# A change to a kernel

A Trainium2 kernel in raw Bass. Each change is traced through the code before it is run; then its result is given, and at the end why.

## The inputs

From the reference program:

~~~python
D_MODEL = 1024
BATCH = 1
SEQ = 512
DEPTH = 2
GRID_W = 64
CTX_LEN = 256
N_MIXERS = 3
DN_ALPHA = (2 * DEPTH) ** 0.25
DN_BETA = (8 * DEPTH) ** -0.25
LN_EPS = 1e-5
RK_HEAD = 64
RK_HEADS = D_MODEL // RK_HEAD
RK_DECAY_LORA = 64
RK_ICLR_LORA = 64
RK_GATE_LORA = 128
RK_DECAY_SCALE = math.exp(-0.5)
RK_GN_EPS = 64e-5
POOL_WINDOWS = (2, 4, 8, 16)
POOL_GROUP = D_MODEL // len(POOL_WINDOWS)
GDN_HEAD = 128
GDN_HEADS = D_MODEL // GDN_HEAD
GDN_CONV = 4
GDN_CHUNK = 64
GDN_NORM_EPS = 1e-6
GDN_IN = 4 * D_MODEL + 4 * GDN_HEADS
D_FF = 2816
N_EXPERTS = 8
TOP_K = 2
D_FF_EXPERT = 1408
N_RWKV_LAYERS = len(range(0, DEPTH, N_MIXERS))
N_POOL_LAYERS = len(range(1, DEPTH, N_MIXERS))
N_GDN_LAYERS = len(range(2, DEPTH, N_MIXERS))
N_DENSE_LAYERS = len(range(0, DEPTH, 2))
N_MOE_LAYERS = len(range(1, DEPTH, 2))
DEPTH_2 = 1
HEAD_DIM = 64
MIX_WIDTH = D_MODEL
WIDTH_A = MIX_WIDTH // 2
WIDTH_B = MIX_WIDTH - WIDTH_A
N_HEADS_A = WIDTH_A // HEAD_DIM
CONV_WIDTH = 3
def setup_inputs(seed=0):
    out = dict(first_inputs(seed))
    for name, value in second_inputs(seed + 1).items():
        if name != "x":
            out[name + "_2"] = value
    return out
def setup_inputs(seed=0):
    import zlib
    import numpy as np
    out = dict(_drawn_inputs(seed))
    spreads = {}
    factors = {'ctx': 5.675,
     'c_ctx': 5.844,
     'rk_w1': 3.408,
     'rk_w2': 3.507,
     'rk_k_k': 6.218,
     'rk_lnx_g': 3.09,
     'rk_lnx_b': 8.0,
     'moe_router_b': 5.662,
     'norm1_g_2': 3.198,
     'q_norm_a_2': 8.0,
     'k_norm_a_2': 8.0,
     'q_norm_b_2': 8.0,
     'k_norm_b_2': 8.0,
     'lambda_q1_2': 3.799,
     'lambda_k1_2': 3.555,
     'lambda_q2_2': 4.277,
     'lambda_k2_2': 3.64,
     'conv_b_2': 5.056}
    for name, (base, spread) in spreads.items():
        noise = np.random.default_rng([zlib.crc32(name.encode()), seed]).standard_normal(out[name].shape)
        drawn = base * np.exp(spread * noise) if base else spread * noise
        out[name] = jnp.asarray(drawn.astype(out[name].dtype))
    for name, factor in factors.items():
        out[name] = (out[name] * factor).astype(out[name].dtype)
    return out
~~~

## The kernel

This version passes the check below. Parts that the changes do not touch are left out, as marked.

~~~python
from contextlib import ExitStack
import numpy as np
from concourse import mybir
from concourse.bass import AP, IndirectOffsetOnAxis, ds
F32 = mybir.dt.float32
I32 = mybir.dt.int32
F32R = mybir.dt.float32r
ALU = mybir.AluOpType
ACT = mybir.ActivationFunctionType
AX = mybir.AxisListType.X
P = 128
D = 1024
KT = D // P
# ... lines 14 to 19 left out
FT = FF // P
NE = 8
FE = 1408
ET = FE // P
TT = SEQ // P
# ... lines 25 to 27 left out
ALPHA = float((2 * 2) ** 0.25)
# ... lines 29 to 59 left out
    def __init__(self, sem, names, first=0):
        self.sem, self.names, self.next, self.first = sem, list(names), 0, first
        assert len(set(self.names)) == len(self.names)
    def at(self, name, it=0):
        return it * len(self.names) + self.names.index(name) + (1 + self.first)
# ... lines 65 to 68 left out
    def did(self, name):
        assert self.names[self.next % len(self.names)] == name, (name, self.names[self.next % len(self.names)])
        self.next += 1
        return self.sem, 1
# ... lines 73 to 95 left out
class Split:
# ... lines 97 to 104 left out
    def rest(self, dve, s, trip):
        dve.wait_ge(self.ring.rounded[s], self.ring.splits[s] + trip + 1)
        w = self.ring.buf[s][:, 0:self.width]
        self.nc.vector.tensor_tensor(self.lo[s], w, self.hi[s].bitcast(F32), ALU.subtract).then_inc(self.ring.split[s], 1)
# ... lines 109 to 131 left out
class Stream:
    EARLY, HALF = 9, FT // 2
    def __init__(self, kernel, ctx, name, up=FT):
        self.nc, self.ring, self.name, self.UP = kernel.nc, kernel.ring, name, up
        self.hi, self.lo = ([ctx.enter_context(self.nc.sbuf_tensor(f"sb_{q}_{name}{i}", [P, 2 * KT * P], F32R)) for i in range(2)]
                            for q in ("hi", "lo"))
        self.w_hi, self.w_lo, self.half, self.x_hi, self.x_lo = (
            kernel.sem(f"{name}_{q}") for q in ("weights_leading", "weights_rest", "half_used", "hidden_leading", "hidden_rest"))
# ... lines 140 to 146 left out
        n, at, width = self.where(item)
        before = item - 2
# ... lines 149 to 156 left out
    def rest(self, dve, item):
        n, at, width = self.where(item)
        dve.wait_ge(self.w_hi, item + 1)
        self.nc.vector.tensor_tensor(self.lo[item % 2][:, 0:width], self.ring.buf[n % SLOTS][:, at:at + width],
                                     self.hi[item % 2][:, 0:width].bitcast(F32), ALU.subtract).then_inc(self.w_lo, 1)
    def up(self, pe, ps, n, hi, lo, entered=None):
# ... lines 163 to 198 left out
class Entry:
    def __init__(self, kernel, ctx, name, src, own, gamma, beta, layer, scale, shift, SQ, R, H, HH=None, HL=None):
        self.k, self.nc, self.src, self.own, self.SQ, self.R, self.H, self.HH, self.HL = kernel, kernel.nc, src, own, SQ, R, H, HH, HL
# ... lines 202 to 210 left out
        self.dve_m = kernel.marks(name + "_dve", (["s01", "s23", "s03"] + [f"c{k}" for k in range(KT)] if center else
                                                  ["q7", "q6", "s67", "q5", "s57"]) + ["by"] + ["scaled"] * center + ["plus", "rec"]
                                  + [x for k in range(KT + 2) for x in [f"n{k}"] * (k < KT) + [f"h{k - 2}"] * (k >= 2 and k % 2 == 0)]
                                   * (HH is not None))
# ... lines 215 to 218 left out
    def tensor(self, pe, idle=None):
        ps, src, SQ, mean = self.k.ps, self.src, self.SQ, self.k.con("mean")
        if self.center:
            for x, part in enumerate((src[:, 6, :], src[:, 7, :], SQ[:, 2, :], SQ[:, 0, :])):
                if x == 2:
                    pe.wait_ge(self.pool_m.sem, self.pool_m.at("s45"))
                if x == 3:
                    pe.wait_ge(self.dve_m.sem, self.dve_m.at("s03"))
                last = pe.matmul(ps[:, 6, :], mean, part, start=(x == 0), stop=(x == 3))
            last.then_inc(*self.pe_m.did("mean"))
        for k in self.squares:
            pe.wait_ge(self.act_m.sem, self.act_m.at(f"q{k}"))
            last = self.k.quarter_sums(pe, SQ[:, k, :], k == 0, k == KT - 1)
            self.k.keep_warm(pe, 0, 1, P)
        if not self.center:
            pe.wait_ge(self.dve_m.sem, self.dve_m.at("s57"))
            last = self.k.quarter_sums(pe, SQ[:, 7, :], False, True)
        last.then_inc(*self.pe_m.did("var"))
        self.k.keep_warm(pe, 0, 2)
        pe.wait_ge(self.dve_m.sem, self.dve_m.at("rec"))
        self.k.quarter_spread(pe, self.R).then_inc(*self.pe_m.did("wide"))
        self.k.keep_warm(pe, 0, idle or 5)
    def scalar_sums(self, act, weights):
        S, dve_m, act_m = self.nc.scalar, self.dve_m, self.act_m
# ... lines 243 to 251 left out
    def scalar(self, act, weights, ahead=None):
        S, dve_m, act_m = self.nc.scalar, self.dve_m, self.act_m
# ... lines 254 to 268 left out
        V, SQ, R, src, own, dve_m, act_m, ps = (self.nc.vector, self.SQ, self.R, self.src, self.own, self.dve_m, self.act_m, self.k.ps)
# ... lines 270 to 297 left out
    def vector(self, dve, weights):
        V, src, own, dve_m, act_m = self.nc.vector, self.src, self.own, self.dve_m, self.act_m
        self.vector_sums(dve, weights)
        def whole(k):
            if k % 2:
                dve.wait_ge(act_m.sem, act_m.at(f"h{k}"))
            else:
                dve.wait_ge(self.k.s_hi, self.k.parted + k + 1)
                V.tensor_scalar(self.H[:, k, :], own[:, k, :], self.cols[:, 0, k:k + 1], self.cols[:, 1, k:k + 1], ALU.mult,
                                ALU.add).then_inc(*dve_m.did(f"h{k}"))
                dve.wait_ge(dve_m.sem, dve_m.at(f"h{k}"))
            V.tensor_tensor(self.HL[:, k, :], self.H[:, k, :], self.HH[:, k, :].bitcast(F32), ALU.subtract).then_inc(self.k.s_lo, 1)
        for k in range(KT + 2):
            if k < KT:
                V.tensor_tensor(self.k.quarters(own[:, k, :]), self.k.quarters(src[:, k, :]), self.k.factor(), ALU.mult).then_inc(*dve_m.did(f"n{k}"))
            if k >= 2:
                whole(k - 2)
class Norm:
    def __init__(self, kernel, src, gamma, beta, layer, scale, shift, SQ, R):
        self.k, self.nc, self.src, self.gamma, self.beta, self.SQ, self.R = kernel, kernel.nc, src, gamma, beta, SQ, R
        self.layer, self.scale, self.shift = layer, scale, shift
        tiles = range(KT)
        self.pe_m, self.act_m, self.dve_m, self.pool_m = (Marks(sem, names, at) for sem, names, at in zip(kernel.norm_sems, (
            ["mean", "var", "wide"], [f"q{k}" for k in tiles] + ["root"] + [f"x{k}" for k in tiles],
            ["s01", "s23", "s03"] + [f"c{k}" for k in tiles] + ["rec"] + [f"n{k}" for k in tiles] + [f"h{k}" for k in tiles],
            ["s45"]), kernel.normed))
# ... lines 324 to 327 left out
    def tensor(self, pe, idle):
        ps, src, SQ, mean = self.k.ps, self.src, self.SQ, self.k.con("mean")
        for x, part in enumerate((src[:, 6, :], src[:, 7, :], SQ[:, 2, :], SQ[:, 0, :])):
            if x == 2:
                pe.wait_ge(self.pool_m.sem, self.pool_m.at("s45"))
            if x == 3:
                pe.wait_ge(self.dve_m.sem, self.dve_m.at("s03"))
            last = pe.matmul(ps[:, 6, :], mean, part, start=(x == 0), stop=(x == 3))
        last.then_inc(*self.pe_m.did("mean"))
        for k in range(KT):
            pe.wait_ge(self.act_m.sem, self.act_m.at(f"q{k}"))
            last = self.k.quarter_sums(pe, SQ[:, k, :], k == 0, k == KT - 1)
            self.k.keep_warm(pe, 0, 1, P)
        last.then_inc(*self.pe_m.did("var"))
        self.k.keep_warm(pe, 0, 2)
        pe.wait_ge(self.dve_m.sem, self.dve_m.at("rec"))
        self.k.quarter_spread(pe, self.R).then_inc(*self.pe_m.did("wide"))
        self.k.keep_warm(pe, 0, idle)
    def scalar(self, act, weights):
        S, src, dve_m, act_m = self.nc.scalar, self.src, self.dve_m, self.act_m
# ... lines 348 to 356 stand in the diff
                         scale=self.gamma[:, k:k + 1]).then_inc(*act_m.did(f"x{k}"))
    def vector(self, dve, weights):
        V, src, SQ, R, ps, dve_m, act_m = self.nc.vector, self.src, self.SQ, self.R, self.k.ps, self.dve_m, self.act_m
        for a, b in ((0, 1), (2, 3)):
            V.tensor_tensor(SQ[:, a // 2, :], src[:, a, :], src[:, b, :], ALU.add).then_inc(*dve_m.did(f"s{a}{b}"))
        dve.wait_ge(dve_m.sem, dve_m.at("s23"))
        V.tensor_tensor(SQ[:, 0, :], SQ[:, 0, :], SQ[:, 1, :], ALU.add).then_inc(*dve_m.did("s03"))
        dve.wait_ge(self.pe_m.sem, self.pe_m.at("mean"))
        for k in range(KT):
            V.tensor_tensor(src[:, k, :], src[:, k, :], ps[:, 6, :], ALU.subtract).then_inc(*dve_m.did(f"c{k}"))
        weights()
        dve.wait_ge(act_m.sem, act_m.at("root"))
        V.reciprocal(R[:, 0:P], R[:, 0:P]).then_inc(*dve_m.did("rec"))
        dve.wait_ge(self.pe_m.sem, self.pe_m.at("wide"))
        for k in range(KT):
            V.tensor_tensor(self.k.quarters(src[:, k, :]), self.k.quarters(src[:, k, :]), self.k.factor(), ALU.mult).then_inc(*dve_m.did(f"n{k}"))
        mod = self.k.mod
        for k in range(KT):
            dve.wait_ge(act_m.sem, act_m.at(f"x{k}"))
            V.tensor_scalar(self.k.H[:, k, :], self.k.X[:, k, :], mod[:, self.layer, self.scale + k, 0:1],
                            mod[:, self.layer, self.shift + k, 0:1], ALU.mult, ALU.add).then_inc(*dve_m.did(f"h{k}"))
# ... lines 378 to 394 left out
def project(pe, ring, ps, n, m_tiles, k_tiles, moving, width=BANK, between=None):
# ... lines 396 to 405 left out
class Kernel:
# ... lines 407 to 410 left out
    def sb(self, ctx, name, *shape):
        return ctx.enter_context(self.nc.sbuf_tensor("sb_" + name, [P, *shape], F32))
    def right(self, ctx, name):
        return ctx.enter_context(self.nc.sbuf_tensor("sb_" + name, [P, KT, SEQ], F32, side="right"))
    def before(self, name, *shape):
        with self.nc.sbuf_tensor(f"sb_{name}", [P, *shape], F32) as early:
            pass
        return early
    def shared(self, ctx, name, *shape):
        with self.nc.sbuf_tensor(f"sb_{name}", [P, *shape], F32) as whole:
            pass
        return whole, ctx.enter_context(self.nc.sbuf_tensor(f"sb_{name}_rest", [P, *shape], F32R))
    def marks(self, name, names, first=0):
        return Marks(self.sem(name), names, first)
    def sem(self, name):
        sem = self.nc.alloc_semaphore(name=name)
        self.held.append(sem)
        return sem
# ... lines 429 to 435 left out
    def con(self, name, i=0, n=P):
        a = CONST[name][0] + i
        return self.cst[:, a:a + n] if a < KEPT else self.masks[:, a - KEPT:a - KEPT + n]
    def keep_warm(self, pe, bank, products, width=BANK):
        for _ in range(products):
            pe.matmul(self.ps[:, bank, 0:width], self.con("ones"), self.cst[:, 0:width], start=True, stop=True)
# ... lines 442 to 462 left out
            self.mod = self.sb(ctx, "mod", 3, 48, 2)
            self.tiny = self.sb(ctx, "tiny", 8)
            self.cs = self.sb(ctx, "c_silu", 3, KT, 2)
            self.ps = ctx.enter_context(nc.psum_tensor("ps", [P, 8, BANK], F32))
# ... lines 467 to 486 left out
    def rwkv(self):
        YG = xr = self.B0
        with ExitStack() as mix:
# ... lines 490 to 493 left out
            with ExitStack() as parts:
                XKL, XVL, XVH, SPARE = (parts.enter_context(self.nc.sbuf_tensor(f"sb_{n}", [P, KT, TOK], F32R))
# ... lines 496 to 502 left out
    def opening(self, h, xx, xk, xv, xr, TW, TA, TG, s_wr, KV1, s_kst, XKL, XVL, XVH, SPARE):
        nc, A, ring, ps, mod = self.nc, self.A, self.ring, self.ps, self.mod
        S, V, G = nc.scalar, nc.vector, nc.gpsimd
# ... lines 506 to 509 left out
        s_in = [self.sem(f"open_w_in{i}") for i in range(NADA)]
        s_x, s_lw, s_hd, s_ha = self.sem("x_in"), self.sem("lora_in"), self.sem("h_dve"), self.sem("h_act")
        s_shd, s_shp = self.sem("shift_dve"), self.sem("shift_pool")
        dve_m = self.marks("mix_dve", [f"{q}{k}" for q in ("xa",) for k in range(KT)] + ["xg"]
                           + [f"{q}{k}" for q in ("xk", "xv") for k in range(KT)] + ["xr"])
# ... lines 515 to 527 left out
        with ExitStack() as st:
# ... lines 529 to 531 left out
            XH, XL, whole = (XKH, XVH), (XKL, XVL), (xk, xv)
# ... lines 533 to 545 left out
            with nc.Block() as block:
# ... lines 547 to 659 left out
                def _(act):
# ... lines 661 to 678 left out
                    def weights(c):
                        act.wait_ge(s_in[c], 32)
                        if c >= 3:
                            act.wait_ge(s_kd, c - 2)
                            act.wait_ge(s_vd, c - 2)
                        S.activation(w_hi[c % 3], raw[c % 3], ACT.Copy).then_inc(s_wh, 1)
# ... lines 685 to 723 left out
                def _(pool):
# ... lines 725 to 735 left out
                    for k in range(4, KT):
                        to, back = (CTX + GRID_W, CTX) if k < 6 else (CTX, CTX + GRID_W)
# ... lines 738 to 779 left out
                    def weights(c):
                        dve.wait_ge(s_wh, c + 1)
                        V.tensor_tensor(w_lo[c % 3], raw[c % 3], w_hi[c % 3].bitcast(F32), ALU.subtract).then_inc(s_wl, 1)
# ... lines 783 to 843 left out
    def pairs(self, TW, TA, TG, YG, xr, s_wr, s_kst):
        nc, A, ring, ps = self.nc, self.A, self.ring, self.ps
        V, S, G = nc.vector, nc.scalar, nc.gpsimd
# ... lines 847 to 963 left out
        with ExitStack() as st:
# ... lines 965 to 996 left out
            with nc.Block() as block:
# ... lines 998 to 1131 left out
                def _(pe):
# ... lines 1133 to 1196 left out
                    for kind, p, x in plan:
# ... lines 1198 to 1229 left out
                        def at(d):
                            return slice(chunk_at(n, d), chunk_at(n, d) + CH)
# ... lines 1232 to 1316 left out
                        elif head == "Y":
# ... lines 1318 to 1320 left out
                            for d in range(2):
                                to = d * CH
# ... lines 1323 to 1331 left out
                def _(act):
# ... lines 1333 to 1405 left out
                    for kind, p, x in plan:
# ... lines 1407 to 1445 left out
                        elif head == "Y":
# ... lines 1447 to 1449 left out
                            to, step = chunk_at(n, 0) - CTX, SEQ + chunk_at(n, 1) - chunk_at(n, 0)
# ... lines 1451 to 1540 left out
    def residual(self, name, src, n, m_tiles, k_tiles, moving, layer, gate, alpha, load_x=None, parts=False):
        with ExitStack() as st:
            split = None
            if parts:
                split = Split(self.nc, st, self.ring, name, m_tiles * k_tiles * P)
                split.whole = [moving(k) for k in range(k_tiles)]
                split.x_hi, split.x_lo = (st.enter_context(self.nc.sbuf_tensor(f"sb_{name}_{q}", [P, k_tiles, SEQ], F32R))
                                          for q in ("xh", "xl"))
            self.residual_block(name, src, n, m_tiles, k_tiles, moving, layer, gate, alpha, load_x, split)
        if parts:
            self.parted += k_tiles
            split.end(n)
        else:
            self.ring.end(n)
    def residual_block(self, name, src, n, m_tiles, k_tiles, moving, layer, gate, alpha, load_x, split):
        nc, ring, ps, X = self.nc, self.ring, self.ps, self.X
        T = X if alpha is None else self.T
        V = nc.vector
# ... lines 1559 to 1620 left out
    def norm(self, name, src, gamma, beta, layer, scale, shift):
        with ExitStack() as st:
            SQ, R = self.sb(st, name + "sq", KT, SEQ), self.sb(st, name + "r", SEQ)
            whole = Norm(self, src, gamma, beta, layer, scale, shift, SQ, R)
# ... lines 1625 to 1639 left out
    def ffn(self):
        nc, A, ring, ps, H, X, mod = self.nc, self.A, self.ring, self.ps, self.H, self.X, self.mod
        S, V = nc.scalar, nc.vector
# ... lines 1643 to 1646 left out
        NB, UP = 24, 16
# ... lines 1648 to 1651 left out
        with ExitStack() as st:
            HID, REST = self.shared(st, "hid", FT, SEQ)
            G, ACC = self.sb(st, "silu", SLOTS, SEQ), self.sb(st, "ada_acc", 2, BANK)
            AW = [H[:, 4 * i:4 * i + 4, :].rearrange("p k n -> p (k n)") for i in range(2)]
            def ada_load(sp, j):
                for half in range(2):
                    if j:
                        sp.wait_ge(s_ada, KT * (j - 1) + 4 * half + 4)
                    sp.dma_start(AW[half], A["w_ada"][NB + 2 * j + half]).then_inc(s_aw[half], 16)
# ... lines 1661 to 1700 left out
            def whole(k):
                return HID[:, k, :]
            with nc.Block() as block:
                @block.sync
                def _(sp):
                    for s, trip, c in steps(FT + KT):
# ... lines 1707 to 1710 left out
                            sp.dma_start(ring.buf[s][:, 0:FT * P], A["w_ffn2"][c - FT]).then_inc(ring.loaded[s], 16)
                        if c == 6:
# ... lines 1713 to 1720 stand in the diff
                    with pool.Fori(0, ITEMS + 2) as i:
                        pool.dma_start(self.A["x_rows"][ds(i * P, P), :], self.A["zeros"][:, 0:D]).then_inc(s_zero, 16)
# ... lines 1723 to 1726 left out
                def _(pe):
                    enter.tensor(pe)
                    for c in range(FT):
                        flow.up(pe, ps, c, lambda k: HH[:, k, :], lambda k: HL[:, k, :], (self.s_lo, self.parted))
                        if 5 <= c < 5 + UP:
# ... lines 1732 to 1738 left out
                def _(act):
                    enter.scalar(act, lambda: flow.leading(act, 0), lambda: flow.leading(act, 1))
                    for s, trip, c in steps(FT):
# ... lines 1742 to 1745 left out
                        if c == 12:
                            act.wait_ge(enter.act_m.sem, enter.act_m.at(f"x{KT - 1}"))
                            S.activation(X[:, :, :], X[:, :, :], ACT.Copy, scale=ALPHA).then_inc(s_scaled, 1)
# ... lines 1749 to 1758 left out
                def _(dve):
                    enter.vector(dve, lambda: flow.rest(dve, 0))
                    for s, trip, c in steps(FT):
# ... lines 1762 to 1769 left out
                        V.tensor_tensor(whole(c), G[:, s, :], ps[:, 2 * s + 1, :], ALU.mult).then_inc(ring.drained[s], 1)
# ... lines 1771 to 1796 left out
        self.T = self.right(self.t, "t_again")
    def pool(self):
        nc, ring, ps, X, T = self.nc, self.ring, self.ps, self.X, self.T
        V, S = nc.vector, nc.scalar
        R, WIDE = SEQ // GRID_W, GRID_W + 2 * PADW
# ... lines 1802 to 1805 left out
        s_w, s_pe, s_a, s_zero = (self.sem(f"pool_{q}") for q in ("w", "done", "scaled", "edges"))
        s_made, s_tok, s_rows = (self.sem(f"pool_{q}") for q in ("matrix", "by_token", "rows_copied"))
        dve_m = self.marks("pool_dve", [f"n{k}" for k in order] + [x for g in narrow for x in
                                                                  [f"s{g}.{i}" for i in range(g + 1)] + [f"mean{g}", f"pooled{g}"]] + ["gps"])
        act_m = self.marks("pool_act", [f"h{k}" for k in order] + [f"x{k}" for k in order])
        Q, MADE = self.B0, 11
        with ExitStack() as st:
# ... lines 1813 to 1822 left out
            with nc.Block() as block:
# ... lines 1824 to 1827 left out
                def _(pool):
# ... lines 1829 to 1831 left out
                    G = nc.gpsimd
                    for at in (0, PADW + GRID_W):
                        G.memset(eye[0][:, :, at:at + PADW], 0.0).then_inc(s_made, 1)
                    G.tensor_scalar(eye[0][:, :, inside], grid(self.con("id")), 1.0, None, ALU.mult).then_inc(s_made, 1)
# ... lines 1836 to 1847 left out
                            G.tensor_tensor(MAT[:, i - 2, :], MAT[:, i - 2, :], self.con("id"), ALU.subtract).then_inc(s_made, 1)
# ... lines 1849 to 1898 left out
                def _(dve):
                    def mine(name):
                        dve.wait_ge(dve_m.sem, dve_m.at(name))
# ... lines 1902 to 1929 left out
                    V.tensor_tensor(gps[:, :], self.col("pscale", 0, 8), self.mod[:, 1, 16:24, 0], ALU.mult).then_inc(
                        *dve_m.did("gps"))
                    mine("gps")
                    for x, m in enumerate(order):
                        dve.wait_ge(s_a, x + 1)
                        dve.wait_ge(s_pe, x + 1)
                        V.scalar_tensor_tensor(out=T[:, m, :], in0=ps[:, m, :], scalar=gps[:, m:m + 1], in1=T[:, m, :],
                                               op0=ALU.mult, op1=ALU.add)
    def moe(self):
        with ExitStack() as st:
            self.row_at = st.enter_context(self.nc.sbuf_tensor("sb_row_at", [P, TT, 2], I32))
            self.items = st.enter_context(self.nc.sbuf_tensor("sb_items", [P, ITEMS + 2], I32))
            self.gates = self.sb(st, "gates", TT, 2)
            self.experts()
            self.collect()
        self.norm("ln11", self.T, self.col("lng", 24, 8), self.col("lnb", 24, 8), 1, 8, 0)
    def token_rows(self, buf, t):
        return buf[:, 2 * t:2 * t + 2, :].rearrange("p a n -> p (a n)")
    def experts(self):
        nc, A, ring, ps, H = self.nc, self.A, self.ring, self.ps, self.H
        HT, EXTRA = self.T, ITEMS - NE
        s_rc, s_l, s_pre, s_tr, s_ht, s_spread = (self.sem(q) for q in (
            "router_in", "logits", "prefix", "h_turned", "h_rows", "rows_spread"))
        route = self.marks("router_dve", ["number", "flat", "lg", "gt", "eq", "eqlow", "beats", "rank", "first", "sel", "second", "max", "shift",
                                          "pre", "cnt", "pick", "gtc", "nt", "excl", "start", "fixed", "end", "total", "ge",
# ... lines 1955 to 1961 stand in the diff
        assert ROUND % SLOTS == 0 and KT * 2 * HCOL == SLOT and ET * YCOL == SLOT
        HTB = (3, 4, 3)
# ... lines 1964 to 1970 left out
        def trip_marks(name, names):
            return self.marks(name, names, len(names))
# ... lines 1973 to 1976 left out
        dve_m = trip_marks("moe_dve", [f"hid{c}" for c in range(5)] + ["t0", "hid5", "hid6", "t1", "hid7", "t2", "x0", "x1"])
# ... lines 1978 to 1980 left out
        with ExitStack() as st:
# ... lines 1982 to 1984 left out
            G, HR = self.sb(st, "esilu", 2, HCOL), self.sb(st, "hid_rows", FE)
            YO = self.sb(st, "y_rows_out", D)
            (XH, XL), (HH, HL) = parted("x_feat", KT, P), parted("hid_feat", 12, P)
            with nc.sbuf_tensor("sb_moe_w_first", [P, SLOT], F32):
                SQ = self.before("moe_squares", KT + 1, SEQ)
            WH, WL = parted("moe_w", SLOTS, SLOT)
            whole = Norm(self, self.T, self.col("lng", 16, 8), self.col("lnb", 16, 8), 1, 32, 24, SQ[:, 0:KT, :], SQ[:, KT, :])
            raw = [*ring.buf, *(t[:, :, :].rearrange("p k n -> p (k n)")[:, 0:SLOT] for t in (self.B0, self.H, self.T))]
            L = self.sb(st, "logit", TT, NE)
# ... lines 1994 to 2000 left out
            rw, rb, low = self.sb(st, "rw", KT * NE), self.sb(st, "rb", NE), G[:, 1, 0:NE * NE]
# ... lines 2002 to 2004 left out
            flat = HR[:, 2 * P:2 * P + SEQ]
# ... lines 2006 to 2012 left out
            with nc.Block() as block:
# ... lines 2014 to 2016 left out
                def _(sp):
# ... lines 2018 to 2026 left out
                    sp.dma_start(rw[:, :], A["w_router"]).then_inc(s_rc, 16)
# ... lines 2028 to 2045 left out
                    sp.wait_ge(route.sem, route.at("items"))
# ... lines 2047 to 2055 left out
                def _(pe):
                    def turn_x(half):
                        for k in range(4):
                            at = (4 * half + k) * P
                            last = pe.transpose(ps[:, XB[half], k * P:(k + 1) * P], XI[:, at:at + P], self.con("id"))
                        return last
                    def turn_hidden(b, i):
                        pe.wait_ge(dve_m.sem, dve_m.at(f"hid{min(UP - 1, ((4 * b + 4) * P - 1) // HCOL)}", i))
                        for k in range(4 * b, min(4 * b + 4, ET)):
                            last = pe.transpose(ps[:, HTB[b], (k % 4) * P:(k % 4 + 1) * P], HR[:, k * P:(k + 1) * P],
                                                self.con("id"))
                        last.then_inc(*pe_m.did(f"t{b}"))
                    def three(out, x_hi, x_lo, w_hi, w_lo, first, end):
# ... lines 2069 to 2081 stand in the diff
                            n = 2 * t + g
                            if n >= 4:
                                pe.wait_ge(s_ht, n - 3)
                            for k in range(4):
# ... lines 2086 to 2097 stand in the diff
                            last = pe.matmul(ps[:, 7, t * NE:(t + 1) * NE], before[:, :] if u == t else self.con("ones"),
                                             sel[:, u, :], start=(u == 0), stop=(u == t))
                    for u in range(TT):
                        last = pe.matmul(ps[:, 7, TT * NE:(TT + 1) * NE], self.con("ones"), sel[:, u, :],
                                         start=(u == 0), stop=(u == TT - 1))
                    last.then_inc(s_pre, 1)
                    self.keep_warm(pe, 4, 2)
                    pe.wait_ge(s_ht, 8)
                    pe.wait_ge(route.sem, route.at("pick"))
                    for half in range(2):
                        for k in range(4):
                            for t in range(TT):
                                last = pe.matmul(ps[:, XB[half], k * P:(k + 1) * P], HT[:, 2 * t + half, k * P:(k + 1) * P],
# ... lines 2111 to 2113 left out
                    pe.wait_ge(route.sem, route.at("items"))
                    n = count(pe)
                    pe.wait_ge(s_first_t, 2)
                    with pe.Fori(0, n) as i:
                        for c in range(ROUND):
                            s, at = slot_at(c, i)
                            pe.wait_ge(parts[s], at + RAW // SLOTS + 1)
                            if c < UP:
                                if c == 0:
                                    pe.wait_ge(dve_m.sem, dve_m.at("x1", i - 1))
                                if c < 2:
                                    pe.wait_ge(dve_m.sem, dve_m.at(f"hid{UP - 2 + c}", i - 1))
# ... lines 2126 to 2134 left out
                            else:
# ... lines 2136 to 2140 left out
                                for k in range(ET):
                                    if j == 0 and k == 8:
                                        turn_hidden(2, i)
                                        pe.wait_ge(s_x, i * 16 + 16)
                                        for half in range(2):
                                            turn_x(half).then_inc(*pe_m.did(f"x{half}"))
# ... lines 2147 to 2153 left out
                def _(act):
# ... lines 2155 to 2172 left out
                    for half in range(2):
                        act.wait_ge(s_picked, half + 1)
                        S.activation(XH[:, 4 * half:4 * half + 4, :], ps[:, XB[half], :].rearrange("p (k n) -> p k n", n=P),
                                     ACT.Copy).then_inc(s_first_hi, 1)
                    act.wait_ge(route.sem, route.at("items"))
                    n = count(act)
                    with act.Fori(0, n) as i:
                        def turned(b):
# ... lines 2181 to 2192 left out
                        for half in range(2):
                            act.wait_ge(pe_m.sem, pe_m.at(f"x{half}", i))
                            S.activation(XH[:, 4 * half:4 * half + 4, :], ps[:, XB[half], :].rearrange("p (k n) -> p k n", n=P),
                                         ACT.Copy).then_inc(*act_m.did(f"x{half}"))
# ... lines 2197 to 2204 left out
                def _(dve):
# ... lines 2206 to 2208 left out
                    def rest(c, i, between=None):
                        s, at = slot_at(c, i)
                        dve.wait_ge(rounded[s], at + 1)
                        if between is not None:
                            rest_of(c, i, slice(0, SLOT // 2))
                            between()
                        rest_of(c, i, slice(SLOT // 2 if between is not None else 0, SLOT)).then_inc(parts[s], 1)
                    def x_rest(half):
                        b = ps[:, XB[half], :].rearrange("p (k n) -> p k n", n=P)
                        return V.tensor_tensor(XL[:, 4 * half:4 * half + 4, :], b, XH[:, 4 * half:4 * half + 4, :].bitcast(F32),
                                               ALU.subtract)
                    def mine(name):
# ... lines 2221 to 2233 stand in the diff
                    own = L[:, :, :].unsqueeze(3).broadcast_to(full)
                    V.tensor_tensor(cmp[:, :, :, :], other, own, ALU.is_gt).then_inc(*did("gt"))
                    V.tensor_tensor(eq[:, :, :, :], other, own, ALU.is_equal).then_inc(*did("eq"))
                    mine("eq")
                    tie = low[:, :].rearrange("p (a b) -> p a b", b=NE).unsqueeze(1).broadcast_to(full)
                    V.tensor_tensor(eq[:, :, :, :], eq[:, :, :, :], tie, ALU.mult).then_inc(*did("eqlow"))
                    mine("eqlow")
                    V.tensor_tensor(cmp[:, :, :, :], cmp[:, :, :, :], eq[:, :, :, :], ALU.add).then_inc(*did("beats"))
                    mine("beats")
                    V.tensor_reduce(rank[:, :, :], cmp[:, :, :, :], AX, ALU.add).then_inc(*did("rank"))
                    mine("rank")
                    V.tensor_scalar(first[:, :, :], rank[:, :, :], 0.5, None, ALU.is_lt).then_inc(*did("first"))
                    V.tensor_scalar(sel[:, :, :], rank[:, :, :], 1.5, None, ALU.is_lt).then_inc(*did("sel"))
                    mine("sel")
                    V.tensor_tensor(second[:, :, :], sel[:, :, :], first[:, :, :], ALU.subtract).then_inc(*did("second"))
                    V.tensor_reduce(mx[:, :, 0:1], L[:, :, :], AX, ALU.max).then_inc(*did("max"))
# ... lines 2250 to 2255 stand in the diff
                    mine("pre")
                    for t in range(TT):
                        last = V.tensor_scalar(pick[:, t, :], number, row[:, t, 0:1], sel[:, t, 0:1], ALU.is_equal, ALU.mult)
                    last.then_inc(*did("pick"))
                    mine("cnt")
                    V.tensor_tensor(c3[:, :, :], cnt[:, :].unsqueeze(2).broadcast_to([P, NE, 3]),
                                    steps[:, 1:4].unsqueeze(1).broadcast_to([P, NE, 3]), ALU.is_gt).then_inc(*did("gtc"))
                    mine("gtc")
                    V.tensor_reduce(nt[:, :], c3[:, :, :], AX, ALU.add).then_inc(*did("nt"))
                    mine("nt")
# ... lines 2266 to 2304 left out
                    V.tensor_copy(self.row_at[:, :, :], rowf[:, :, :]).then_inc(*did("rows"))
# ... lines 2306 to 2322 left out
                    V.tensor_reduce(self.gates[:, :, 1:2], tmp2[:, :, :], AX, ALU.add).then_inc(*did("gates"))
                    n = count(dve)
                    with dve.Fori(0, n) as i:
                        def turned(b):
# ... lines 2327 to 2340 left out
                        for half in range(2):
                            dve.wait_ge(act_m.sem, act_m.at(f"x{half}", i))
                            x_rest(half).then_inc(*dve_m.did(f"x{half}"))
# ... lines 2344 to 2346 left out
                def _(pool):
# ... lines 2348 to 2352 left out
                    pool.wait_ge(route.sem, route.at("rows"))
                    pool.wait_ge(s_ht, 8)
                    for t in range(TT):
                        for c in range(2):
                            nc.gpsimd.indirect_dma_start(
                                A["x_rows"], IndirectOffsetOnAxis(ap=self.row_at[:, t, c:c + 1], axis=0),
                                self.token_rows(HT, t), None).then_inc(s_spread, 16)
# ... lines 2360 to 2369 left out
                        pool.sem_inc(*pool_m.did("y_written"))
    def collect(self):
        nc, A, ps, T, X = self.nc, self.A, self.ps, self.T, self.X
# ... lines 2373 to 2380 stand in the diff
                for t in range(TT):
# ... lines 2382 to 2419 stand in the diff
        with ExitStack() as st:
            NORM = self.before("qkv_squares", KT + 1, SEQ)
            QK = self.sb(st, "qk", 16, SEQ)
# ... lines 2423 to 2428 left out
        self.residual("wout", A["w_out"], 4, 2, KT, lambda k: self.B0[:, k, :], 2, 16, None, parts=True)
# ... lines 2430 to 2432 left out
    def qkv(self, QK, VV, lam, NORM, s_g):
        nc, A, ring, ps, H = self.nc, self.A, self.ring, self.ps, self.H
        V, S = nc.vector, nc.scalar
# ... lines 2436 to 2438 left out
        lam_d, lam_p, lam_a = self.marks("lam_dve", ["prod", "sub", "lam"]), self.sem("lam_pe"), self.sem("lam_act")
# ... lines 2440 to 2443 left out
        with nc.sbuf_tensor("sb_qkv_hh", [P, KT, SEQ], F32R, side="right") as HH:
            with nc.sbuf_tensor("sb_qkv_hl", [P, KT, SEQ], F32R, side="right") as HL:
                pass
        self.T, self.B0 = self.right(self.t, "t_more"), self.right(self.b, "b0_more")
        with ExitStack() as st:
            SQ, R = H, self.sb(st, "qk_r", SEQ)
# ... lines 2450 to 2454 left out
            with nc.Block() as block:
# ... lines 2456 to 2476 left out
                def _(pe):
# ... lines 2478 to 2481 left out
                    def values(c, tiles):
                        half = c % 2
# ... lines 2484 to 2604 left out
    def heads(self, QK, VV, lam, O, s_g):
        nc, ps = self.nc, self.ps
        V, S, G = nc.vector, nc.scalar, nc.gpsimd
# ... lines 2608 to 2634 left out
                                   (dve_names, "scale", tile_at(n, WIDE_A)), (dve_names, "oa", tile_at(n, OUT_A)),
# ... lines 2636 to 2640 left out
        pe_m, act_m, dve_m = self.marks("at_pe", pe_names), self.marks("at_act", act_names), self.marks("at_dve", dve_names)
        pool_m = self.marks("at_pool", [f"q{t}.{kind}" for t in range(TT) for kind in (1, 0)])
        s_gain = self.sem("gain_scaled")
        with ExitStack() as st:
# ... lines 2645 to 2647 left out
            flat = self.H[:, :, :].rearrange("p k n -> p (k n)")
# ... lines 2649 to 2849 left out
        nc, A, ring, ps, X, H, mod = self.nc, self.A, self.ring, self.ps, self.X, self.H, self.mod
        V, S = nc.vector, nc.scalar
# ... lines 2852 to 3100 left out
~~~

## The check

Each version is built for the chip and then run in the instruction-level simulator with its race detector on. The run must end, and the outputs must be finite and agree with the reference within bounds. A version can fail by a data race, a semaphore race, a deadlock, NaN or inf, wrong values, a read of memory that it has not written, or a refusal by the build. The simulator fills memory that was never written with NaN and refuses most reads of bytes that still belong to an earlier tile.

## Change 1, to the kernel above

~~~diff
--- before.py
+++ after.py
@@ -348,9 +348,9 @@
         for k in range(KT):
             act.wait_ge(dve_m.sem, dve_m.at(f"c{k}"))
             S.activation(self.SQ[:, k, :], src[:, k, :], ACT.Square).then_inc(*act_m.did(f"q{k}"))
-        weights()
         act.wait_ge(self.pe_m.sem, self.pe_m.at("var"))
         S.activation(self.R[:, 0:P], self.k.ps[:, 7, 0:P], ACT.Sqrt, bias=self.k.tiny[:, 0:1]).then_inc(*act_m.did("root"))
+        weights()
         for k in range(KT):
             act.wait_ge(dve_m.sem, dve_m.at(f"n{k}"))
             S.activation(self.k.X[:, k, :], src[:, k, :], ACT.Identity, bias=self.beta[:, k:k + 1],
@@ -1713,8 +1713,9 @@
                             sp.wait_ge(self.s_lo, self.parted + KT)
                         if 6 <= c < 6 + UP:
                             ada_load(sp, c - 6)
-                        if c >= FT:
-                            ada_load(sp, UP + c - FT)
+                        if c > FT:
+                            ada_load(sp, UP + c - FT - 1)
+                    ada_load(sp, NB - 1)
                 @block.gpsimd
                 def _(pool):
                     enter.pool()
@@ -1955,7 +1956,7 @@
                                           "past", "of", "held", "capped", "items", "later", "later128", "base", "over", "row", "jump",
                                           "moved", "ra0", "ra1", "rb0", "rb1", "rows",
                                           "num", "den", "rec", "gate", "ga0", "ga1", "gb0", "gates"])
-        s_exp, s_number, s_lt = self.sem("router_exp"), self.sem("row_numbers"), self.sem("logits_turned")
+        s_exp, s_number = self.sem("router_exp"), self.sem("row_numbers")
         V, S = nc.vector, nc.scalar
         UP, DOWN = FE // HCOL, D // YCOL
         ROUND = UP + DOWN
@@ -2069,13 +2070,15 @@
                         pe.matmul(out, x_lo, w_hi, start=first, stop=False)
                         pe.matmul(out, x_hi, w_lo, start=False, stop=False)
                         return pe.matmul(out, x_hi, w_hi, start=False, stop=end)
-                    whole.tensor(pe, 2)
+                    whole.tensor(pe, 8)
                     pe.wait_ge(s_rc, 80)
                     pe.matmul(ps[:, 6, 0:P], self.con("ones"), before[:, :], start=True, stop=True).then_inc(s_number, 1)
-                    self.keep_warm(pe, 0, 3)
                     for k in range(KT):
                         pe.wait_ge(whole.dve_m.sem, whole.dve_m.at(f"h{k}"))
-                        last = pe.matmul(ps[0:NE, 4, :], rw[:, k * NE:(k + 1) * NE], H[:, k, :], start=(k == 0), stop=(k == KT - 1))
+                        for g in range(4):
+                            last = pe.matmul(ps[32 * g:32 * g + NE, 4, 0:P].rearrange("p (a n) -> p a n", n=32), rw[:, k * NE:(k + 1) * NE],
+                                             H[:, k, :].rearrange("p (a g n) -> p a g n", g=4, n=32)[:, :, g, :],
+                                             start=(k == 0), stop=(k == KT - 1))
                     last.then_inc(s_l, 1)
                     for t in range(TT):
                         for g in range(2):
@@ -2086,12 +2089,6 @@
                                 last = pe.transpose(ps[:, n % 4, k * P:(k + 1) * P], H[:, 4 * g + k, t * P:(t + 1) * P],
                                                     self.con("id"))
                             last.then_inc(s_tr, 1)
-                            if n == 1:
-                                pe.wait_ge(route.sem, route.at("flat"))
-                                for u in range(TT):
-                                    last = pe.matmul(ps[:, 6, u * NE:(u + 1) * NE], flat[0:NE, u * P:(u + 1) * P],
-                                                     self.con("id")[0:NE, 0:NE], start=True, stop=True)
-                                last.then_inc(s_lt, 1)
                     pe.wait_ge(route.sem, route.at("sel"))
                     for t in range(TT):
                         for u in range(t + 1):
@@ -2221,13 +2218,13 @@
                         dve.wait_ge(route.sem, route.at(name))
                     did = route.did
                     full = [P, TT, NE, NE]
-                    whole.vector(dve, lambda: rest(0, 0))
+                    whole.vector(dve, lambda: None)
                     dve.wait_ge(s_number, 1)
                     V.tensor_copy(number, ps[:, 6, 0:P]).then_inc(*did("number"))
                     dve.wait_ge(s_l, 1)
-                    V.tensor_copy(flat[0:NE, :], ps[0:NE, 4, :]).then_inc(*did("flat"))
-                    dve.wait_ge(s_lt, 1)
-                    V.tensor_tensor(L[:, :, :], ps[:, 6, 0:TT * NE].rearrange("p (t e) -> p t e", e=NE),
+                    V.transpose(flat[:, 0:P], ps[:, 4, 0:P]).then_inc(*did("flat"))
+                    mine("flat")
+                    V.tensor_tensor(L[:, :, :], flat[:, 0:P].rearrange("p (t n) -> p t n", n=32)[:, :, 0:NE],
                                     rb[:, :].unsqueeze(1).broadcast_to([P, TT, NE]), ALU.add).then_inc(*did("lg"))
                     mine("lg")
                     other = L[:, :, :].unsqueeze(2).broadcast_to(full)
@@ -2250,6 +2247,7 @@
                     mine("max")
                     V.tensor_tensor(Z[:, :, :], L[:, :, :], mx[:, :, 0:1].broadcast_to([P, TT, NE]),
                                     ALU.subtract).then_inc(*did("shift"))
+                    rest(0, 0)
                     dve.wait_ge(s_pre, 1)
                     V.tensor_copy(row[:, :, :], ps[:, 7, 0:TT * NE].rearrange("p (t e) -> p t e", e=NE)).then_inc(*did("pre"))
                     V.tensor_copy(cnt[:, :], ps[:, 7, TT * NE:(TT + 1) * NE]).then_inc(*did("cnt"))
@@ -2373,8 +2371,8 @@
         V, S = nc.vector, nc.scalar
         YA, YB = self.B0, self.H
         s_in = [self.sem(f"moe_back{t}") for t in range(TT)]
-        s_t, s_pe, s_left = self.sem("moe_T"), self.sem("moe_turned"), self.sem("first_bank_read")
-        dve_m = self.marks("collect_dve", [f"{q}{t}" for t in range(TT) for q in ("a", "b")])
+        s_act, s_pe, s_dve = self.sem("moe_T_then_gated"), self.sem("moe_turned"), self.sem("summed_then_first_bank_read")
+        s_first = [self.sem(f"first_choice_back{t}") for t in range(TT)]
         with nc.Block() as block:
             @block.gpsimd
             def _(pool):
@@ -2382,38 +2380,49 @@
                     for c, buf in enumerate((YA, YB)):
                         nc.gpsimd.indirect_dma_start(
                             self.token_rows(buf, t), None, A["y_rows"],
-                            IndirectOffsetOnAxis(ap=self.row_at[:, t, c:c + 1], axis=0)).then_inc(s_in[t], 16)
+                            IndirectOffsetOnAxis(ap=self.row_at[:, t, c:c + 1], axis=0)).then_inc((s_first, s_in)[c][t], 16)
             @block.scalar
             def _(act):
-                S.activation(T[:, :, :], X[:, :, :], ACT.Copy, scale=ALPHA).then_inc(s_t, 1)
+                S.activation(T[:, :, :], X[:, :, :], ACT.Copy, scale=ALPHA).then_inc(s_act, 1)
+                for t in range(TT):
+                    ya = self.token_rows(YA, t)
+                    act.wait_ge(s_first[t], 16)
+                    S.activation(ya, ya, ACT.Copy, scale=self.gates[:, t, 0:1]).then_inc(s_act, 1)
             @block.tensor
             def _(pe):
                 self.keep_warm(pe, 7, 8)
                 for t in range(TT):
-                    pe.wait_ge(dve_m.sem, dve_m.at(f"b{t}"))
+                    pe.wait_ge(s_dve, t + 1)
                     for m in range(KT):
-                        last = pe.transpose(ps[:, m, t * P:(t + 1) * P], YA[:, 2 * t + m // 4, (m % 4) * P:(m % 4 + 1) * P],
+                        at = (m % 2 * 2 + t % 2) * P
+                        last = pe.transpose(ps[:, 4 * (t // 2) + m // 2, at:at + P], YA[:, 2 * t + m // 4, (m % 4) * P:(m % 4 + 1) * P],
                                             self.con("id"))
-                        if t == TT - 1:
+                        if t % 2:
                             last.then_inc(s_pe, 1)
-                pe.wait_ge(s_left, 1)
+                pe.wait_ge(s_dve, TT + 1)
                 self.keep_warm(pe, 0, 4)
             @block.vector
             def _(dve):
+                def residual(half, tiles):
+                    to = slice(half * TT // 2 * P, (half + 1) * TT // 2 * P)
+                    for m in tiles:
+                        dve.wait_ge(s_pe, half * KT + (m | 1) + 1)
+                        turned = ps[:, 4 * half + m // 2, m % 2 * 2 * P:(m % 2 + 1) * 2 * P]
+                        last = V.scalar_tensor_tensor(out=T[:, m, to], in0=turned, scalar=self.mod[:, 1, 40 + m, 0:1],
+                                                      in1=T[:, m, to], op0=ALU.mult, op1=ALU.add)
+                        if half and m == 0:
+                            last.then_inc(s_dve, 1)
                 for t in range(TT):
                     ya, yb = self.token_rows(YA, t), self.token_rows(YB, t)
-                    dve.wait_ge(s_in[t], 32)
-                    V.tensor_scalar(ya, ya, self.gates[:, t, 0:1], None, ALU.mult).then_inc(*dve_m.did(f"a{t}"))
-                    dve.wait_ge(dve_m.sem, dve_m.at(f"a{t}"))
+                    dve.wait_ge(s_in[t], 16)
+                    dve.wait_ge(s_act, t + 2)
                     V.scalar_tensor_tensor(out=ya, in0=yb, scalar=self.gates[:, t, 1:2], in1=ya,
-                                           op0=ALU.mult, op1=ALU.add).then_inc(*dve_m.did(f"b{t}"))
-                dve.wait_ge(s_t, 1)
-                for m in range(KT):
-                    dve.wait_ge(s_pe, m + 1)
-                    last = V.scalar_tensor_tensor(out=T[:, m, :], in0=ps[:, m, :], scalar=self.mod[:, 1, 40 + m, 0:1],
-                                                  in1=T[:, m, :], op0=ALU.mult, op1=ALU.add)
-                    if m == 0:
-                        last.then_inc(s_left, 1)
+                                           op0=ALU.mult, op1=ALU.add).then_inc(s_dve, 1)
+                    if t == TT // 2:
+                        dve.wait_ge(s_act, 1)
+                        residual(0, range(KT // 2))
+                residual(0, range(KT // 2, KT))
+                residual(1, range(KT))
     def attention(self):
         nc, A, ring, ps, X, T, H, mod = self.nc, self.A, self.ring, self.ps, self.X, self.T, self.H, self.mod
         V, S = nc.vector, nc.scalar
~~~

### Trace

1. Hunks in order.
   - `Norm.scalar`: `weights()` moves from before the `var` wait to after `root`.
   - FFN sync queue: ada items 16..23 shift by one trip, and the last goes after the loop (buffers `AW` in `H`, semaphores `s_ada`, `s_aw`).
   - Router semaphores: `s_lt` goes.
   - Router on PE: warm-up becomes 8. Logits go to bank 4 as four quadrant groups, and the turn through bank 6 is removed.
   - Router on DVE: `rest(0, 0)` moves after `shift`. `V.transpose` fills `flat[:, 0:P]`, and `L` reads it.
   - `collect`: `s_first[t]` is split from `s_in[t]`, ACT scales `ya`, the PSUM layout goes by token half, and `s_act`, `s_pe`, `s_dve` carry the order.

2. Can moving `weights()` close a cycle? In `Norm.vector`, the `c{k}` are issued before DVE's `weights()`. ACT needs those for `q{k}`, PE needs the squares for `var`, and ACT then runs `root` followed by its weights. When DVE waits on rounded weights, it has already issued all that `root` depends on. DVE's own `root` wait comes earlier. No edge points back.

3. Does ACT's weight write hit the squares? `sb_moe_w_first` reserves SLOT = 8·2·176 = 2816 floats, 11264 bytes, below `SQ`. `SQ` and `R` begin after that, so a write of the first leading slot misses both. A later write is no worse for `SQ`. `rest(0, 0)` also moves later. The printed PE code first asks for `parts` inside its Fori, and DVE reaches `rest` without needing that loop.

4. Ada loads, with FT = 22, UP = 16, NB = 24. Trips 6..21 issue j = 0..15. Before, trips 22..29 issued 16..23. Now trip 22 issues none, trips 23..29 issue 16..22, and `ada_load(sp, NB - 1)` issues 23. Every j appears once, in order, and each reuse still waits `KT * (j - 1) + 4 * half + 4`.

5. Could the delay deadlock? Item 16 now follows the weight load of trip 23. That load needs an older ring slot, used before trip 22's products, so a product waiting on item 16 does not block it while the ring holds at least two slots. The same holds one trip on for j = 17..22, and item 23 follows the last load. The consumer lines are left out, but the one-trip slack fits the ring.

6. Router matmul at k = 0, g = 3. The output is partitions 96..103, bank 4, columns 0..127 viewed as [8, 4, 32]. The stationary operand is [128, 8]. The moving view picks token a·128 + 96 + n, shape [128, 4, 32], so shapes agree. Start partitions 0/32/64/96 are legal column tiles.

7. Do four groups open at once in bank 4 clear each other? Each has `start=(k == 0)`. The Trainium skill's PSUM page says a first matmul clears its bank only on the quadrants it writes, and groups in different quadrants of one bank are independent. Each g has its own quadrant, so the sums over k survive.

8. The transpose reads all 128 partitions, while the logits fill 8 of each 32. Who wrote partitions 8..31? `ps` is one kernel-long tensor, and `pool()` reads `ps[:, m, :]` for every m, with bank 4 in full among them, so that bank held finite products on every partition. Printed PE work since then in this block goes to banks 0, 6 and 7, and `quarter_spread` to banks 2..5 on every partition. The stale rows become columns 8..31 of each block, and `[:, :, 0:NE]` drops them. They are neither unwritten nor consumed.

9. Layout. The VectorE page describes the DVE transpose as independently transposed 32×32 blocks, so input (32g+e, 32a+n) lands at (32g+n, 32a+e). `L[p, t, e]` reads column 32t+e at p = 32g+n, which is token 128t+p. This matches the old meaning. One PSUM input and an SBUF output are legal for DVE.

10. Ordering around it. `s_l` follows the last matmul at k = 7. PE then writes banks 0..3. Its next bank-4 write, `keep_warm(pe, 4, 2)`, follows the `sel` wait, which is after `flat`. `mine("flat")` protects the same-engine read. The mark list still has number, flat, lg in order. `rb` is covered because `s_number` follows PE's `s_rc` wait. `flat` now spans all partitions of HR columns 256..383. The lines placing its neighbours are left out, though the old version already wrote columns 256..767 on eight partitions.

11. `collect`, ACT against DVE. `s_act` is 1 after `T`, then t+2 after `ya` of t. ACT waits for its own gather, `s_first[t]` = 16. DVE waits `s_in[t]` = 16 for `yb` and `s_act` at 2, 3, 4, 5. ACT alone increments it on a FIFO queue, so no different increment can meet the wait. A pointer scale is a permitted ACTIVATE operand, and `gates` was written in the previous block.

12. Bank map. For t = 0, m = 5: bank 2, column 256. For t = 1, m = 5: bank 2, column 384. DVE for half 0, m = 5 reads bank 2, columns 256..511, and updates tokens 0..255. For t = 2, m = 0: bank 4, column 0. For t = 3, m = 7: bank 7, column 384. Both halves tile eight banks exactly.

13. Does DVE read a bank PE still fills? `s_pe` rises only for odd t, reaching 8 then 16. For half 0, m = 0, the wait is (0|1)+1 = 2, so tile 1 in the same bank is also finished. For half 1, m = 6, it is 8+7+1 = 16. During `residual(0, ...)`, PE writes banks 4..7 only. Each bank is complete before its reader.

14. Progress. DVE increments to 3 at t = 2, then waits for `s_pe` up to 4. Those transposes need only `s_dve` at 2. It then reaches 4, and `residual(1, ...)` follows. The fifth increment is on half 1, m = 0, after all bank-0 reads on DVE's FIFO queue. PE's `keep_warm(pe, 0, 4)` waits for 5, so it cannot overlap them.

15. Weighing. Semaphores grow by a few, and the total cannot be formed. The riskiest new access is the full-partition transpose of bank 4, closed by the `s_l` wait, the earlier full-bank products and the `0:NE` slice. The residual uncertainty is builder acceptance of that operand and the hidden HR overlays. No printed line leads to a failure, so the forecast is a pass.

Verdict before the run: it passes the check (chance of passing: 84 in 100).

### Result

The version passed the check. It also gave the right result on a Trainium2 chip.

## Why change 1 passed

A near version failed with a data race:

~~~text
PsumBankConflict: PSUM bank conflict (core 0): PE WRITE(ps) and the earlier DVE READ(ps) both use PSUM bank 0, partitions 0-31, and nothing orders them: the earlier instruction is DVE instruction #2422 and engine PE is only synchronized with DVE instructions through #2421.
[cut]
~~~

From that version to this one:

~~~diff
--- before.py
+++ after.py
@@ -2395,5 +2395,6 @@
                     pe.wait_ge(s_dve, t + 1)
                     for m in range(KT):
-                        last = pe.transpose(ps[:, m, t * P:(t + 1) * P], YA[:, 2 * t + m // 4, (m % 4) * P:(m % 4 + 1) * P],
+                        at = (m % 2 * 2 + t % 2) * P
+                        last = pe.transpose(ps[:, 4 * (t // 2) + m // 2, at:at + P], YA[:, 2 * t + m // 4, (m % 4) * P:(m % 4 + 1) * P],
                                             self.con("id"))
                         if t % 2:
@@ -2406,6 +2407,7 @@
                     to = slice(half * TT // 2 * P, (half + 1) * TT // 2 * P)
                     for m in tiles:
-                        dve.wait_ge(s_pe, half * KT + m + 1)
-                        last = V.scalar_tensor_tensor(out=T[:, m, to], in0=ps[:, m, to], scalar=self.mod[:, 1, 40 + m, 0:1],
+                        dve.wait_ge(s_pe, half * KT + (m | 1) + 1)
+                        turned = ps[:, 4 * half + m // 2, m % 2 * 2 * P:(m % 2 + 1) * 2 * P]
+                        last = V.scalar_tensor_tensor(out=T[:, m, to], in0=turned, scalar=self.mod[:, 1, 40 + m, 0:1],
                                                       in1=T[:, m, to], op0=ALU.mult, op1=ALU.add)
                         if half and m == 0:
~~~

The riskiest place is `collect`, where DVE now starts the residual before PE has finished its transposes. At `t == TT // 2`, DVE posts the sum of t = 2, which lifts `s_dve` to 3 and frees PE to turn tile 2. DVE then runs `residual(0, range(KT // 2))`.

In the near version every tile used `ps[:, m, t * P:(t + 1) * P]`. PE's tile 2, m = 0 therefore wrote bank 0, columns 256..383, while DVE read columns 0..255 of bank 0. The message names a PE write and an earlier DVE read of bank 0, with PE synchronized only through #2421. Likely #2421 is the sum that posts 3 and #2422 the first residual read. Disjoint columns do not help: the Trainium skill's PSUM page counts a collision per bank and quadrant.

This version writes bank `4 * (t // 2) + m // 2`. Tiles 0 and 1 go to banks 0..3, tiles 2 and 3 to banks 4..7, so the freed transposes miss the banks of half 0. Two m now share a bank, and the wait `half * KT + (m | 1) + 1` holds DVE until both are written in both tiles. Before the closing `keep_warm(pe, 0, 4)`, PE waits for `TT + 1` = 5. DVE posts that at half 1, m = 0, after its bank-0 reads.

The trace in hindsight. The forecast was right. Steps 12 to 14 decided it: the bank map, the pair wait and the final 5.

Step 13 is false in "PE writes banks 4..7 only". DVE's first residual needs `s_pe` at 2, so PE may still be on t = 1, m = 2..7, writing banks 1..3. The pair wait, which the same step computes, protects the bank being read.

The pass settles the doubt over builder acceptance of the DVE transpose from PSUM and over the left-out HR neighbours of `flat`. Step 5 rested on left-out ring and ada consumer lines, step 3 on left-out slot lines, and step 10 on the left-out load of `rb`. The separate chip run gave the right result.

To carry over. When a consumer's PSUM reads are moved ahead of the producer's later writes, list the bank of each read and of each write already released by a semaphore, and check that two tiles sharing a bank are both awaited; disjoint columns of one bank do not separate them.
